# A change to a kernel

A Trainium2 kernel in raw Bass. Each change is traced through the code before it is run; then its result is given, and at the end why.

## The inputs

From the reference program:

~~~python
D_MODEL = 1024
BATCH = 1
SEQ = 256
DEPTH = 2
HEAD_DIM = 64
ROT_DIM = HEAD_DIM // 4
ROPE_THETA = 500000.0
NORM_EPS = 1e-6
NEG_INF = -1e30
MOBA_HEADS = 8
MOBA_BLOCK = 256
MOBA_TOPK = 3
MOBA_Q_CHUNK = 32
NSA_HEADS = 8
NSA_KV_HEADS = 2
NSA_GROUP = NSA_HEADS // NSA_KV_HEADS
NSA_CMP_LEN = 32
NSA_CMP_STRIDE = 16
NSA_CMP_HIDDEN = 256
NSA_SEL_BLOCK = 64
NSA_SEL_TOPK = 16
NSA_WINDOW = 512
NSA_Q_CHUNK = 32
NSA_FORCE = 1e4
DIFF_HEADS = 8
DIFF_QK_DIM = HEAD_DIM
DIFF_V_DIM = 2 * HEAD_DIM
DIFF_Q_CHUNK = 128
FFN_HIDDEN = -(-8 * D_MODEL // (3 * 256)) * 256
MOBA_W = MOBA_HEADS * HEAD_DIM
NSA_Q_W = NSA_HEADS * HEAD_DIM
NSA_KV_W = 3 * 2 * NSA_KV_HEADS * HEAD_DIM
NSA_GATE_W = 3 * NSA_HEADS
SPARSE_IN = 3 * MOBA_W + NSA_Q_W + NSA_KV_W + NSA_GATE_W
SPARSE_SPLITS = [MOBA_W, 2 * MOBA_W, 3 * MOBA_W, 3 * MOBA_W + NSA_Q_W, 3 * MOBA_W + NSA_Q_W + NSA_KV_W]
SPARSE_OUT = MOBA_W + NSA_Q_W
DIFF_OUT = DIFF_HEADS * DIFF_V_DIM
GRID_W = 64
CTX_LEN = 256
def setup_inputs(seed=0):
    out = dict(first_inputs(seed))
    for name, value in second_inputs(seed + 1).items():
        if name != "x":
            out[name + "_2"] = value
    return out
def setup_inputs(seed=0):
    import zlib
    import numpy as np
    out = dict(_drawn_inputs(seed))
    spreads = {}
    factors = {'attn_norm': 4.057,
     'moba_q_norm': 8.0,
     'moba_k_norm': 8.0,
     'nsa_q_norm': 8.0,
     'nsa_k_norm': 8.0,
     'nsa_cmp_pos': 7.296,
     'diff_q_norm': 8.0,
     'diff_k_norm': 8.0,
     'diff_out_norm': 5.885,
     'ctx_2': 4.216,
     'norm_g_2': 4.592,
     'pool_scale_2': 8.0,
     'attn_q_g_2': 28.529,
     'attn_k_g_2': 27.093,
     'final_g_2': 8.243}
    for name, (base, spread) in spreads.items():
        noise = np.random.default_rng([zlib.crc32(name.encode()), seed]).standard_normal(out[name].shape)
        drawn = base * np.exp(spread * noise) if base else spread * noise
        out[name] = __import__('jax').numpy.asarray(drawn.astype(out[name].dtype))
    for name, factor in factors.items():
        out[name] = (out[name] * factor).astype(out[name].dtype)
    return out
~~~

## The kernel

This version passes the check below. Parts that the changes do not touch are left out, as marked.

~~~python
from contextlib import ExitStack
import numpy as np
import concourse.bass as bass
from concourse import mybir
F32 = mybir.dt.float32
F32R = mybir.dt.float32r
BF16 = mybir.dt.bfloat16
I32 = mybir.dt.int32
ALU = mybir.AluOpType
ACT = mybir.ActivationFunctionType
AX = mybir.AxisListType.X
P = 128
D = 1024
S = 256
TT = S // P
KT = D // P
# ... lines 17 to 78 left out
def build(nc, x, c, positions, ada_w, ada_b, attn_norm, ffn_norm, ffn_w_gate, ffn_w_up, ffn_w_down,
# ... lines 80 to 85 left out
    with stack:
# ... lines 87 to 93 left out
        res = sb("res", [P, 2, TT, D])
# ... lines 95 to 102 left out
        ring = sb("ring", [P, 2, 2048])
        modrow = sb("modrow", [P, 6, 256])
        gate_b = sb("gate_b", [P, D])
# ... lines 106 to 161 left out
        final_g = wk(8192, D)
# ... lines 163 to 173 left out
        kvc = wk(0, 2048).rearrange("p (t n) -> p t n", t=TT)
# ... lines 175 to 193 left out
        seg("down0", "down", [rows_of(ffn_w_down[0])], 11)
# ... lines 195 to 197 left out
        seg("up1", "pair", [rows_of(ffn_w_gate[1]), rows_of(ffn_w_up[1])], 22)
        seg("down1", "down", [rows_of(ffn_w_down[1])], 11)
        for s_ in range(2):
            seg(f"pool{s_}", "pool", [pool_w_2[0]], 1)
            seg(f"up2{s_}", "up", [rows_of(mlp_w1_2[0])], 16)
            seg(f"down2{s_}", "down", [rows_of(mlp_w2_2[0])], 16)
        seg("kvc", "row", [QKV[:, :, 1024:2048]], 4)
# ... lines 205 to 230 left out
        CMP_RAW = by_name["out0"]["base"]
# ... lines 232 to 237 left out
            return raw_full[raw_at(u) % 4], 16 * (raw_at(u) // 4 + 1)
        tile0_done, quarter_done = sem("tile0_done"), sem("quarter_done")
        raw_full = [sem(f"raw_full{j}") for j in range(4)]
        hi_ready, lo_ready, unit_done = sem("hi_ready"), sem("lo_ready"), sem("unit_done")
        hid_base, n_ = {}, 2
        for s_ in segs:
            if s_["kind"] in ("pair", "up"):
                tag = s_["name"][2:]
                hid_base[tag] = n_
                n_ += s_["count"] // 2 if s_["kind"] == "pair" else s_["count"]
        hid_done, hact_done, hid_sum = sem("hid_done"), sem("hact_done"), sem("hid_sum")
        sum_base, n_ = {}, 0
        for s_ in segs:
            if s_["kind"] in ("pair", "up"):
                sum_base[s_["name"][2:]] = n_
                n_ += s_["count"]
        def hidden_banks(i):
            b = HIDDEN_BANKS[i % 3]
            return ps[:, b:b + 2, :].rearrange("p f (a n) -> p f n a", a=2)
        VECTORS = 24
        RING_UNITS = 4 * VECTORS
        adaw = [ada_w[0], ada_w[1], ada_w_2[0], ada_w_2[1]]
        adab = [ada_b[0:1], ada_b[1:2], ada_b_2[0:1], ada_b_2[1:2]]
        w1c = nsa_cmp_w1[0].rearrange("s l d e -> s (l d) e").rearrange("s (k p) e -> s p k e", p=P)
        def ring_at(g, j):
# ... lines 263 to 272 stand in the diff
        ring_used = sem("ring_used")
        mod_rows, ada_turn, mod_ready, bias_landed = sem("mod_rows"), sem("ada_turn"), sem("mod_ready"), sem("bias_landed")
        x_full = [sem("x_full0"), sem("x_full1")]
# ... lines 276 to 283 stand in the diff
            last_use[slot] = r
        def ring_view(r):
            kind, n = ring_slot[r]
            if kind == "early":
                return wk((r - EARLY.start) * 2048, 2048)
            return wk(8192 + 2048 * n, 2048) if kind == "x" else ring[:, n, :]
        def ring_landed(r):
            kind, n = ring_slot[r]
            return {"early": early_full, "x": x_full, "ring": ring_full}[kind][n], 16 * slot_use[r]
        def ring_dma(eng, r):
            if r >= RING_UNITS:
                return
            a, b = ring_unit(r)
            if slot_before[r] >= 0:
                eng.wait_ge(ring_used, slot_before[r] + 1)
            dst = ring_view(r)
            l, v = a // 6, a % 6
            at = v * D
            src = adaw[l][2 * b * P:(2 * b + 2) * P, :].rearrange("(k p) n -> p k n", p=P)[:, :, at:at + D]
            dst = dst.rearrange("p (k n) -> p k n", k=2)
            eng.dma_start(dst, src).then_inc(ring_landed(r)[0], 16)
        def ring_wait(eng, r):
            eng.wait_ge(*ring_landed(r))
        PANEL_KIND = ["rows"] * 3 + ["res", "res"] + ["rows"] * 3 + ["res", "res"] + ["res"] * 4 + ["rows"] * 3 + ["res", "res"]
        act_emptied, dve_emptied = sem("act_emptied"), sem("dve_emptied")
# ... lines 309 to 312 left out
        PANEL_SEGS = ["in0_2", "in0_0", "in0_1", "out0", "down0", "in1_0", "in1_1", "in1_2", "out1", "down1",
                      "pool0", "down20", "pool1", "down21", "kvc", "q3", "kvl", "out3", "down3"]
        panel_end = [by_name[n_]["base"] + by_name[n_]["count"] for n_ in PANEL_SEGS]
        gate_psum, gate_copied = sem("gate_psum"), sem("gate_copied")
        NORMS = [(0, 0, 0), (0, 0, 1), (0, 1, 0), (0, 1, 1), (0, 2, 0), (0, 2, 1), (1, 2, 0), (1, 2, 1),
                 (1, 3, 0), (0, 3, 0), (0, 3, 1)]
        RESIDUALS_BEFORE = [0, 1, 2, 3, 4, 5, 6, 7, 8, 8, 9, 10]
        GATES = [(0, 0, 0), (0, 0, 1), (1, 0, 0), (1, 0, 1), (2, 0, 0), (2, 0, 1), (2, 1, 0), (2, 1, 1), (3, 0, 0), (3, 0, 1)]
# ... lines 321 to 325 left out
        def q_groups(stage):
            if stage == 0:
                def src(r, t):
                    if r < 8:
                        return r0[:, t, r * P:(r + 1) * P]
                    if r < 12:
                        return r0[:, t, 1536 + (r - 8) * P:1536 + (r - 7) * P]
                    y, g = {12: (2, 0), 13: (2, 1), 14: (3, 0), 15: (3, 1), 16: (0, 0), 17: (0, 1), 18: (1, 0), 19: (1, 1)}[r]
                    return kd0[:, t, y, g, :]
                order = (8, 9, 6, 7, 0, 1, 2, 3, 4, 5)
                return [([src(r, t) for r in (2 * g, 2 * g + 1) for t in range(TT)], qt0[:, 2 * g:2 * g + 2, :]) for g in order]
            if stage == 1:
                return [([r1[:, t, r * P:(r + 1) * P] for r in (2 * g, 2 * g + 1) for t in range(TT)],
                         qt1[:, 2 * g:2 * g + 2, :]) for g in range(8)]
            q = [([q3[:, t, r * P:(r + 1) * P] for r in (2 * g, 2 * g + 1) for t in range(TT)],
                  qt3[:, 2 * g:2 * g + 2, :]) for g in range(4)]
            k = [([src[:, t, h * P:(h + 1) * P] for src in (kvc, kvl) for t in range(TT)], kt3[:, h, :]) for h in range(4)]
            return q + k
        class Att:
            pass
        def att(stage):
            a = Att()
            a.n = stage
            a.scores, a.negmax, a.exps = sem(f"a{stage}_scores"), sem(f"a{stage}_negmax"), sem(f"a{stage}_exps")
            a.turned, a.pT, a.pv = sem(f"a{stage}_turned"), sem(f"a{stage}_pT"), sem(f"a{stage}_pv")
            a.taken, a.mixed = sem(f"a{stage}_taken"), sem(f"a{stage}_mixed")
            a.steps = {0: 12, 1: 8, 3: 8}[stage]
# ... lines 353 to 359 stand in the diff
            if stage == 1:
                a.mix = wk(base, 2 * a.width).rearrange("p (b m n) -> p b m n", b=2, m=1)
                base += 2 * a.width
            a.pt = wk(base, 2 * a.maps * a.width).rearrange("p (b m n) -> p b m n", b=2, m=a.maps)
            a.scale = float(HD2 if stage == 3 else HD) ** -0.5
            return a
        ATT = {n: att(n) for n in (0, 1, 3)}
        out_rows = {0: r0, 1: r1, 3: q3}
        HEADS = [(0, 2), (0, 0), (0, 1), (1, 0), (1, 1), (3, 0), (3, 1), (3, 2)]
        head_squares = sem("head_squares")
        def heads_of(layer, n):
            if layer == 0:
                if n == 0:
                    views = [r0[:, t, 0:1024].rearrange("p (a b d) -> p a b d", a=2, b=8) for t in range(TT)]
                elif n == 1:
                    views = [r0[:, t, 1536:2048].rearrange("p (a b d) -> p a b d", a=1, b=8) for t in range(TT)]
                else:
                    views = [r0[:, t, 2048:2816].rearrange("p (a z b d) -> p a z b d", a=3, z=2, b=2)[:, :, 0] for t in range(TT)]
                lo, hi = ((0, 2), (2, 3), (3, 6))[n]
                at = 14384 if n == 1 else 7728
                return views, HD, [wk(at + (512 if n == 1 else 1024) * t, 512 if n == 1 else 1024) for t in range(TT)], gains[:, lo:hi, :], IN0_ORDER.index(n)
            if layer == 1:
                views = [r1[:, t, 1024 * n:1024 * n + 1024].rearrange("p (a b d) -> p a b d", a=1, b=16) for t in range(TT)]
                return views, HD, [wk(6144 + 2048 * t, 1024) for t in range(TT)], gains[:, 6 + n:7 + n, :], 5 + n
            rows, gn, nh = ((kvc, 1, 4), (q3, 0, 8), (kvl, 1, 4))[n]
# ... lines 385 to 391 left out
        def _(sp):
# ... lines 393 to 416 left out
            def compression_dma(j):
                before = CMP_RAW + j - 4
                sp.wait_ge(lo_ready, 2 * (before + 1))
                slot = (CMP_RAW + j) % 4
                dst = wraw[:, slot, :].rearrange("p (k e) -> p k e", k=8)
                sp.dma_start(dst, w1c[j % 2][:, (j // 2) * 8:(j // 2 + 1) * 8, :]).then_inc(raw_full[slot], 16)
# ... lines 423 to 446 left out
            sp.dma_start(final_g, final_g_2.rearrange("(a n) -> a n", a=1).to_broadcast([P, D])).then_inc(sem("final_landed"), 16)
# ... lines 448 to 453 left out
        @block.scalar
        def _(act):
            chained = [0]
            chain = sem("act_chain")
            ring_next = [0]
            step_no = [0]
            panel_no = [0]
            norm_no = [0]
            gate_no = [0]
            def link(ins):
                chained[0] += 1
                ins.then_inc(chain, 1)
                act.wait_ge(chain, chained[0])
            def ring_fill(upto):
                while ring_next[0] < min(upto, RING_UNITS):
                    ring_dma(act, ring_next[0])
                    ring_next[0] += 1
            def ada_step(n=1):
                for _ in range(n):
                    g, j = STEP_PLAN[step_no[0]]
                    step_no[0] += 1
                    ring_fill(ring_at(g, j) + 3)
            def bias(l):
                for strm in range(2 if l >= 2 else 1):
# ... lines 478 to 485 stand in the diff
                if u >= 2:
                    act.wait_ge(unit_done, u - 1)
                if s_["kind"] == "down":
                    act.wait_ge(hid_done, hid_base[s_["name"][4:]] + i + 1)
                    at = 512 * i
                    nc.scalar.activation(act_hi[:, u % 2, :], hid[:, at:at + 512], ACT.Copy)
                w = unit_width(s_)
                for h in range(2):
                    part = slice(h * w // 2, (h + 1) * w // 2)
                    nc.scalar.activation(whi[:, u % 2, part], raw_view(u)[:, part], ACT.Copy).then_inc(hi_ready, 1)
            def split_unit(u):
                if u < UNITS:
                    s_ = seg_of(u)
                    split_weights(s_, u - s_["base"])
            def hidden_out(s_, i):
                u = s_["base"] + i
                tag = s_["name"][2:]
                if s_["kind"] == "pair":
                    if i % 2:
                        return
                    n = i // 2
                    act.wait_ge(hid_sum, sum_base[tag] + i + 1)
                    nc.scalar.activation(hbuf[:, n % 2, :], hbuf[:, n % 2, :], ACT.Silu).then_inc(hact_done, 1)
                else:
# ... lines 510 to 515 left out
            def stream(name, hold_last=False):
                s_ = by_name[name]
                if s_["kind"] == "down":
                    act.wait_ge(hid_done, hid_base[name[4:]] + s_["count"])
                first, many, off = STREAM_PLAN.get(name, (0, 0, 0))
                fill_at, fill_to = BESIDE_FILL.get(name, (-1, 0))
                for i in range(s_["count"]):
                    if i < s_["count"] - 2:
                        split_unit(s_["base"] + i + 2)
                    if s_["kind"] != "down":
                        hidden_out(s_, i)
                    if i == s_["count"] - 2 or i == s_["count"] - 1 and not hold_last:
                        split_unit(s_["base"] + i + 2)
                    if 0 <= i - off < 4 * many:
                        ring_fill(ring_at(first, i - off) + 3)
                    if i == fill_at:
                        ring_fill(fill_to)
# ... lines 533 to 538 left out
            def row_segment(name, hold_last=True, ada=False, heads=None, beside=None, own=False):
                s_ = by_name[name]
                for i in range(s_["count"]):
                    if ada:
                        ada_step()
                    if not (hold_last and i == s_["count"] - 1) and not (own and i >= s_["count"] - 2):
                        split_unit(s_["base"] + i + 2)
                    if i == 0 and heads is not None:
                        square_heads(*heads)
                    if beside is not None:
                        beside(i)
# ... lines 550 to 559 left out
            def norm_rows():
                n = norm_no[0]
                norm_no[0] += 1
                strm = NORMS[n][0] if n < len(NORMS) else 0
# ... lines 564 to 568 left out
                for t in range(TT):
                    for h in range(2):
                        if n > 0:
                            act.wait_ge(sem("res_ready"), 4 * RESIDUALS_BEFORE[n] - 3 + 2 * t + h)
                        nc.scalar.activation(junk[:, 2 * t + h, :], res[:, strm, t, 512 * h:512 * h + 512], ACT.Square, scale=1.0 / 32.0,
                                             accum_out=sums[:, n % 2, t, h:h + 1]).then_inc(sem("squares"), 1)
            def norm_columns():
                n = norm_no[0] - 1
                strm, l, f = NORMS[n]
                for b in (1, 3):
# ... lines 579 to 581 left out
                    for k in (2 * b, 2 * b + 1):
                        shift = 0.0 if n in PLAIN else modT[:, l, strm, f, 0, k:k + 1]
                        ins = nc.scalar.activation(full[:, k, :], ps[:, T_BANKS[n][b], (k % 2) * S:(k % 2 + 1) * S], ACT.Identity,
                                                   bias=shift, scale=modA[:, l, strm, f, k:k + 1])
# ... lines 586 to 606 left out
            def attention(stage, beside=None):
# ... lines 608 to 638 left out
                for i in range(a.steps + a.lag + 1):
# ... lines 640 to 643 left out
                    if i < a.ada:
                        ada_step()
                    if beside is not None:
                        beside(i)
# ... lines 648 to 651 left out
            ring_fill(1)
            act.wait_ge(sem("small_params"), 128)
            ring_fill(8)
# ... lines 655 to 669 left out
            row_segment("in0_2", ada=True)
# ... lines 671 to 673 left out
            row_segment("in0_0", heads=(0, 2), ada=True)
# ... lines 675 to 689 left out
            row_segment("in0_1", heads=(0, 0), beside=doubled_keys, ada=True, own=True)
# ... lines 691 to 699 left out
                ins = nc.scalar.activation(hidr[32 * s_:32 * s_ + 30, :], ps[32 * s_:32 * s_ + 30, LINK_BANK, 0:256], ACT.Silu)
            ins.then_inc(sem("cmp_silu"), 1)
            turns(0, 8, 10)
            def compression(i):
                if i == 4:
                    act.wait_ge(sem("cmp_shift"), 1)
                    nc.scalar.activation(cmp_s, cmp_s, ACT.Exp, scale=float(HD) ** -0.5).then_inc(sem("cmp_exp"), 1)
                if i in (8, 10):
                    split_unit(by_name["out0"]["base"] + (i - 8) // 2)
            attention(0, beside=compression)
            out_turn(0)
            row_segment("out0", ada=True)
            next_panel()
            norm(spread_gate=True)
            bias(1)
            held_split("out0")
            stream("up0")
            stream("down0", hold_last=True)
            next_panel()
            norm()
            held_split("down0")
            for n in range(3):
                row_segment(f"in1_{n}", heads=(1, n - 1) if n else None, beside=(lambda i: ring_fill(38) if i == 1 else None) if n == 0 else None)
                panel_rows(r1, 1024 * n, 1024)
                next_panel()
# ... lines 725 to 730 stand in the diff
            out_turn(1)
            def next_vector(i):
                if i == 1:
                    act.wait_ge(ATT[1].taken, ATT[1].steps)
                    ring_fill(52)
            row_segment("out1", beside=next_vector)
            next_panel()
            norm(spread_gate=True)
            bias(2)
            held_split("out1")
            stream("up1")
            stream("down1", hold_last=True)
            next_panel()
            for s_ in range(2):
                act.wait_ge(unit_done, panel_end[9 if s_ == 0 else 11])
                act.dma_start(wk(0, 2048), pool_mats).then_inc(sem("pool_landed"), 16)
                act.dma_start(wk(2048, D), pool_scale_2[0:1].to_broadcast([P, D])).then_inc(sem("pool_landed"), 16)
# ... lines 748 to 782 stand in the diff
            out_turn(3)
            row_segment("out3")
            next_panel()
            norm(spread_gate=True)
            held_split("out3")
            stream("up3")
            stream("down3")
            next_panel()
            norm_rows()
        @block.vector
        def _(dve):
            chained = [0]
            chain = sem("dve_chain")
            step_no = [0]
            panel_no = [0]
            norm_no = [0]
            gate_no = [0]
            def link(ins):
                chained[0] += 1
                ins.then_inc(chain, 1)
                dve.wait_ge(chain, chained[0])
            def vector_out(g):
# ... lines 805 to 813 stand in the diff
            def ada_step(n=1):
                for _ in range(n):
                    g, j = STEP_PLAN[step_no[0]]
                    step_no[0] += 1
                    if j == 3:
                        vector_out(g)
            def columns(l, f):
                dve.wait_ge(ada_turn, 2 * l + f + 1)
                for strm in range(2 if l >= 2 else 1):
                    src = ps[:, ADA_BANK, :].rearrange("p (w q j r) -> p w q j r", w=2, q=2, r=32)[:, :, :, :, strm]
                    for w in range(2):
                        dst = modT[:, l, strm, f, w, :].rearrange("p (j q) -> p q j", q=2)
                        ins = nc.vector.tensor_copy(dst, src[:, w])
                link(ins)
                g = 16 * f + 8 * l if l < 2 else 32 + (l - 2) * 16 + 8 * f
                for strm in range(2 if l >= 2 else 1):
                    ins = nc.vector.scalar_tensor_tensor(out=modA[:, l, strm, f, :], in0=modT[:, l, strm, f, 1, :], scalar=1.0,
                                                         in1=paramT[:, g:g + 8], op0=ALU.add, op1=ALU.mult)
                ins.then_inc(mod_ready, 1)
                dve.wait_ge(mod_ready, 2 * l + f + 1)
            def split_weights(s_, i):
                u = s_["base"] + i
                dve.wait_ge(hi_ready, 2 * u + 1)
                if s_["kind"] == "down":
# ... lines 838 to 868 left out
            def stream(name, hold_last=False, beside=None):
                s_ = by_name[name]
                first, many, off = STREAM_PLAN.get(name, (0, 0, 0))
                for i in range(s_["count"]):
                    if i < s_["count"] - 2:
                        split_unit(s_["base"] + i + 2)
                    hidden_out(s_, i)
                    if i == s_["count"] - 2 or i == s_["count"] - 1 and not hold_last:
                        split_unit(s_["base"] + i + 2)
                    if 0 <= i - off < 4 * many and (i - off) % 4 == 3:
                        vector_out(first + (i - off) // 4)
                    if beside is not None:
                        beside(i)
            def row_segment(name, hold_last=True, ada=False, heads=None, own=False):
                s_ = by_name[name]
                for i in range(s_["count"]):
                    if ada:
                        ada_step()
                    if not (hold_last and i == s_["count"] - 1) and not (own and i >= s_["count"] - 2):
                        split_unit(s_["base"] + i + 2)
                    if heads is not None:
                        heads(i)
# ... lines 891 to 899 left out
            def residual(strm):
# ... lines 901 to 913 left out
                for t in range(TT):
                    for h in range(2):
# ... lines 916 to 922 left out
                        nc.vector.tensor_tensor(res[:, strm, t, cols], res[:, strm, t, cols], tmp[:, t, cols], ALU.add).then_inc(sem("res_ready"), 1)
# ... lines 924 to 933 left out
            def norm_rows():
                n = norm_no[0]
                norm_no[0] += 1
                strm = NORMS[n][0] if n < len(NORMS) else 0
# ... lines 938 to 943 left out
                if n < len(NORMS):
                    for h in range(2):
                        for t in range(TT):
                            cols = slice(512 * h, 512 * h + 512)
                            nc.vector.tensor_scalar(xn[:, t, cols], res[:, strm, t, cols], rstat[:, t:t + 1], None, ALU.mult).then_inc(sem("xn_ready"), 1)
            def norm_columns():
                n = norm_no[0] - 1
                strm, l, f = NORMS[n]
# ... lines 952 to 957 left out
                def modulated(k):
                    src = ps[:, T_BANKS[n][k // 2], (k % 2) * S:(k % 2 + 1) * S]
                    if n in PLAIN:
                        return nc.vector.tensor_scalar(full[:, k, :], src, modA[:, l, strm, f, k:k + 1], None, ALU.mult)
                    return nc.vector.tensor_scalar(full[:, k, :], src, modA[:, l, strm, f, k:k + 1], modT[:, l, strm, f, 0, k:k + 1], ALU.mult, ALU.add)
# ... lines 963 to 1027 left out
            def attention(stage, beside=None):
# ... lines 1029 to 1100 left out
                for i in range(a.steps + a.lag + 1):
# ... lines 1102 to 1107 left out
                    if i < a.ada:
                        ada_step()
                    if beside is not None:
                        beside(i)
# ... lines 1112 to 1121 left out
            nc.vector.memset(modrow[:, :, :], 0.0).then_inc(sem("modrow_zero"), 1)
# ... lines 1123 to 1156 left out
            columns(0, 0)
# ... lines 1158 to 1170 left out
            row_segment("in0_2", ada=True)
            panel_rows(r0, 2048, 792)
            held_split("in0_2")
            row_segment("in0_0", ada=True, heads=lambda i: heads0(2, range(i, min(i + 1, 3))))
# ... lines 1175 to 1178 left out
            row_segment("in0_1", ada=True, heads=lambda i: heads0(0, (i,)), own=True)
# ... lines 1180 to 1254 left out
            attention(0, beside=compression)
            out_turn(0)
            row_segment("out0", ada=True)
            residual(0)
            columns(0, 1)
            norm()
            held_split("out0")
            stream("up0")
            columns(1, 0)
            stream("down0", hold_last=True)
            residual(0)
            norm()
            held_split("down0")
# ... lines 1268 to 1272 left out
            for n in range(3):
                row_segment(f"in1_{n}", heads=(lambda i: heads1(n - 1, i) if i < 3 else None) if n else (lambda i: vector_out(8) if i == 0 else None))
# ... lines 1275 to 1288 left out
            held_split("in1_2")
            turns(1)
            attention(1)
            n = TT * ATT[1].steps
            link(nc.vector.tensor_scalar(stat[:, 0:n], stat[:, 0:n], 1.0 / HD2, EPS, ALU.mult, ALU.add))
            rsqrt(n)
            for h in range(ATT[1].steps):
                for t in range(TT):
                    o = r1[:, t, h * P:(h + 1) * P]
                    ins = nc.vector.scalar_tensor_tensor(out=o, in0=o, scalar=rstat[:, TT * h + t:TT * h + t + 1], in1=gain_o[:, :], op0=ALU.mult, op1=ALU.mult)
                if h % 2 == 1:
                    ins.then_inc(sem("rows1"), 1)
            out_turn(1)
            def second_norm(i):
                if i == 0:
                    vector_out(11)
                if i == 2:
                    columns(1, 1)
            row_segment("out1", heads=second_norm)
            residual(0)
            norm()
            held_split("out1")
            stream("up1", beside=lambda i: vector_out(12) if i == 1 else None)
            columns(2, 0)
            stream("down1", hold_last=True, beside=lambda i: columns(2, 1) if i == 6 else None)
            residual(0)
# ... lines 1315 to 1332 stand in the diff
            acos = [const("ax_cos").rearrange("p (t a b d) -> p t a b d", t=TT, a=1, b=2)[:, t] for t in range(TT)]
            asin = [const("ax_sin").rearrange("p (t a b d) -> p t a b d", t=TT, a=1, b=2)[:, t] for t in range(TT)]
            rot3 = [wk(8192 + 2048 * t, 2048) for t in range(TT)]
            def heads3(n, parts):
                views = head_norm(3, n, parts)
                if n > 0 and 3 in parts:
                    nh = views[0].shape[2]
                    rows = q3 if n == 1 else kvl
# ... lines 1341 to 1348 stand in the diff
                    held_split(name)
# ... lines 1350 to 1356 stand in the diff
            columns(3, 1)
            out_turn(3)
            row_segment("out3")
            residual(0)
            norm()
            held_split("out3")
            stream("up3")
            stream("down3")
            residual(0)
            norm_rows()
            dve.wait_ge(sem("final_landed"), 16)
            for t in range(TT):
                for h in range(2):
                    cols = slice(512 * h, 512 * h + 512)
                    nc.vector.scalar_tensor_tensor(out=xn[:, t, cols], in0=res[:, 0, t, cols], scalar=rstat[:, t:t + 1], in1=final_g[:, cols],
                                                   op0=ALU.mult, op1=ALU.mult).then_inc(sem("out_ready"), 1)
        @block.tensor
        def _(pe):
            mm = nc.tensor.matmul
            step_no = [0]
            panel_no = [0]
            norm_no = [0]
            gate_no = [0]
            bank7 = [None]
# ... lines 1381 to 1391 left out
            def vector_unit(g, j):
# ... lines 1393 to 1398 left out
                for kk in range(2):
                    kt = 2 * j + kk
                    for c_ in range(4):
                        ins = mm(ps[32 * c_:32 * c_ + 32, ADA_BANK, 0:256], cpad[:, 0 if g < 12 else 1, kt, :],
                                 ring_view(r)[:, kk * D + 256 * c_:kk * D + 256 * (c_ + 1)], start=(kt == 0), stop=(kt == KT - 1))
                ins.then_inc(ring_used, 1)
            def ada_step(n=1):
                for _ in range(n):
                    g, j = STEP_PLAN[step_no[0]]
                    step_no[0] += 1
                    vector_unit(g, j)
            def columns(l, f, done):
                pe.wait_ge(mod_rows, done)
                bank7_wait()
                for w in range(2):
                    for q in range(2):
                        ins = nc.tensor.transpose(ps[:, ADA_BANK, (2 * w + q) * P:(2 * w + q + 1) * P], modrow[:, 3 * f + w, q * P:(q + 1) * P], ident)
                ins.then_inc(ada_turn, 1)
                bank7[0] = (mod_ready, 2 * l + f + 1)
# ... lines 1418 to 1436 left out
            def vector_units(g, first, last):
                for j in range(first, last):
                    vector_unit(g, j)
            def row_segment(name, ada=False, beside=None):
                s_ = by_name[name]
                n = panel_no[0]
                panel_no[0] += 1
                w = s_["width"]
                for i in range(4):
                    u = s_["base"] + i
                    if ada:
                        ada_step()
                    if beside is not None:
                        beside(i)
                    res_kind = PANEL_KIND[n] == "res"
                    for t, h, kk in BY_TILE if i == 0 or i == 3 and not res_kind else BY_QUARTER if i == 3 else BY_K:
                        k = 2 * i + kk
                        if t == 0 and h == 0:
                            fed_wait(k)
                            unit_wait(u, kk)
                        if k == 0 and h == 0:
                            emptied(n, t)
                        wd = min(512, w - 512 * h)
                        c0 = kk * w + 512 * h
                        ins = three(ps[:, D_BANKS[2 * t + h], 0:wd], hT_hi[:, k, t * P:(t + 1) * P], hT_lo[:, k, t * P:(t + 1) * P],
                                    whi[:, u % 2, c0:c0 + wd], wlo[:, u % 2, c0:c0 + wd], k == 0, k == KT - 1)
                        if k == KT - 1 and res_kind and (t, h) != (1, 1):
                            ins.then_inc(quarter_done, 1)
                        if k == KT - 1 and not res_kind and (t, h) == (0, 1):
                            ins.then_inc(tile0_done, 1)
                    ins.then_inc(unit_done, 1)
                fed[0] = None
# ... lines 1469 to 1493 left out
            def down_segment(name, beside=None):
# ... lines 1495 to 1517 left out
                for i in range(s_["count"]):
# ... lines 1519 to 1521 left out
                    if beside is not None:
                        beside(i)
            def norm():
                n = norm_no[0]
                norm_no[0] += 1
                strm = NORMS[n][0]
# ... lines 1528 to 1548 left out
            def gate():
                l, strm, f = GATES[gate_no[0]]
# ... lines 1551 to 1558 left out
                for h in range(2):
                    for c_ in range(2):
                        j = 2 * h + c_
                        sl = const("sel1" if strm else "sel0")
                        if c_:
                            pe.wait_ge(sem("gate_half"), gate_no[0] * 2 - 1 + h)
                        ins = mm(ps[:, D_BANKS[h], 256 * c_:256 * (c_ + 1)], sl[32 * j:32 * j + 32, :], modrow[32 * j:32 * j + 32, 2 + 3 * f, :],
                                 start=True, stop=True)
                        ins.then_inc(gate_psum if c_ else sem("gate_half"), 1)
                if pooled:
                    gate_out[0] = (sem("pool_gate"), 2 * strm + 2)
# ... lines 1570 to 1588 left out
            def attention(stage, beside=None):
# ... lines 1590 to 1636 left out
                def values(i):
# ... lines 1638 to 1640 left out
                    if stage == 3:
                        vcol = 512 + (i // 2) * P
                        v = [kvc[:, 0, vcol:vcol + P], kvc[:, 1, vcol:vcol + P], kvl[:, 0, vcol:vcol + P], kvl[:, 1, vcol:vcol + P]]
# ... lines 1644 to 1657 left out
                for i in range(a.steps + a.lag + 1):
# ... lines 1659 to 1664 left out
                    if i < a.ada:
                        ada_step()
                    if beside is not None:
                        beside(i)
# ... lines 1669 to 1688 left out
            columns(0, 0, 2)
            row_segment("in0_2", ada=True)
            row_segment("in0_0", ada=True)
            row_segment("in0_1", ada=True)
# ... lines 1693 to 1752 left out
            attention(0, beside=compression)
            pe.wait_ge(sem("cmp_taken"), 2)
            out_turn(0)
            row_segment("out0", ada=True)
            columns(0, 1, 6)
            gate()
            norm()
            up_segment("up0")
            columns(1, 0, 8)
            down_segment("down0")
            vector_units(8, 0, 4)
            norm()
            for n in range(3):
                row_segment(f"in1_{n}")
            vector_units(9, 0, 2)
            gate()
            idle_products(IDLE_BANK, IDLE_HEADS[1])
            pe.wait_ge(sem("heads1"), 1)
            turns(1)
            turned(1)
            attention(1)
            vector_units(11, 2, 4)
            out_turn(1)
            row_segment("out1", beside=lambda i: columns(1, 1, 12) if i == 2 else None)
            vector_units(12, 0, 2)
            gate()
            vector_units(12, 2, 4)
            norm()
            up_segment("up1")
# ... lines 1782 to 1791 stand in the diff
                n = panel_no[0]
                panel_no[0] += 1
                unit_wait(u, 1)
                for t in range(TT):
                    emptied(n, t)
                    for g in range(4):
                        for kk in range(2):
                            k = 2 * g + kk
                            if t == 0:
                                fed_wait(k)
                            ins = three(ps[:, D_BANKS[2 * t + g // 2], (g % 2) * 256:(g % 2 + 1) * 256], hT_hi[:, k, t * P:(t + 1) * P], hT_lo[:, k, t * P:(t + 1) * P],
                                        whi[:, u % 2, k * 256:(k + 1) * 256], wlo[:, u % 2, k * 256:(k + 1) * 256], kk == 0, kk == 1)
# ... lines 1804 to 1827 stand in the diff
            turned(3)
            attention(3)
            columns(3, 1, 24)
            out_turn(3)
            row_segment("out3")
            gate()
            norm()
            up_segment("up3")
            down_segment("down3")
_INS = ["x", "c", "positions", "ada_w", "ada_b", "attn_norm", "ffn_norm", "ffn_w_gate", "ffn_w_up", "ffn_w_down", "sp_w_in",
        "sp_w_out", "moba_q_norm", "moba_k_norm", "nsa_q_norm", "nsa_k_norm", "nsa_cmp_pos", "nsa_cmp_w1", "nsa_cmp_w2",
        "diff_w_in", "diff_w_out", "diff_q_norm", "diff_k_norm", "diff_lambda", "diff_out_norm", "c_2", "ctx_2", "c_ctx_2",
        "ada_w_2", "ada_b_2", "norm_g_2", "mlp_w1_2", "mlp_w2_2", "pool_w_2", "pool_scale_2", "attn_w_qkv_2", "attn_w_o_2",
        "attn_q_g_2", "attn_k_g_2", "final_g_2"]
def kernel(**inputs):
    import numpy as _np
    import concourse.bacc as _bacc
    from concourse import mybir as _mybir
    from concourse.bass_utils import run_bass_kernel_spmd as _run
    nc = _bacc.Bacc("TRN2", target_bir_lowering=False, num_devices=1, dynamic_dma_scratch_size=1024)
    arrays, args = {}, []
    consts, pool_mats = shape_constants()
    for name, a in [(n, _np.ascontiguousarray(inputs[n])) for n in _INS] + [("consts", consts), ("pool_mats", pool_mats)]:
        arrays[f"in_{name}_dram"] = a
        args.append(nc.dram_tensor(f"in_{name}_dram", a.shape, _mybir.dt.from_np(a.dtype), kind="ExternalInput").ap())
    args.append(nc.dram_tensor("out_0_dram", (1, S, D), F32, kind="ExternalOutput").ap())
# ... lines 1854 to 1856 left out
~~~

## The check

Each version is built for the chip and then run in the instruction-level simulator with its race detector on. The run must end, and the outputs must be finite and agree with the reference within bounds. A version can fail by a data race, a semaphore race, a deadlock, NaN or inf, wrong values, a read of memory that it has not written, or a refusal by the build. The simulator fills memory that was never written with NaN and refuses most reads of bytes that still belong to an earlier tile.

## Change 1, to the kernel above

~~~diff
--- before.py
+++ after.py
@@ -263,10 +263,11 @@
             return 4 * g + j
         def ring_unit(r):
             return r // 4, r % 4
-        STEP_PLAN = [(g, j) for g in range(6) for j in range(4)] + [(9, 2), (9, 3)] + [(10, j) for j in range(4)] + [(11, 0), (11, 1)]
+        STEP_PLAN = [(g, j) for g in range(6) for j in range(4)] + [(9, 2), (9, 3)] + [(10, j) for j in range(4)] + [(11, 0), (11, 1)] \
+            + [(22, 2), (22, 3)] + [(23, j) for j in range(4)]
         STREAM_PLAN = {"up0": (6, 2, 0), "up1": (13, 3, 2), "down1": (16, 1, 0)}
-        BESIDE_FILL = {"down0": (2, 36), "down1": (5, 72), "up20": (2, 80), "up21": (2, 88), "up1": (0, 54)}
-        FOUR_SLOTS = (8, 12, 17, 18, 19, 20, 21, 22)
+        BESIDE_FILL = {"down0": (2, 36), "down1": (5, 72), "up20": (2, 78), "up21": (2, 84), "up1": (0, 54)}
+        WORK_SLOTS = {34: 0, 35: 1, 50: 0, 51: 1, 70: 0, 71: 1, 76: 0, 77: 1, 82: 0, 83: 1}
         EARLY = range(2, 8)
         ring_full = [sem("ring_full0"), sem("ring_full1")]
         early_full = {r: sem(f"early_full{r}") for r in EARLY}
@@ -276,8 +277,7 @@
         ring_slot, slot_use, slot_before = [], [], []
         last_use = {}
         for r in range(RING_UNITS):
-            g, j = r // 4, r % 4
-            slot = ("early", r) if r in EARLY else ("x", j - 2) if g in FOUR_SLOTS and j >= 2 else ("ring", r % 2)
+            slot = ("early", r) if r in EARLY else ("x", WORK_SLOTS[r]) if r in WORK_SLOTS else ("ring", r % 2)
             ring_slot.append(slot)
             slot_before.append(last_use.get(slot, -1))
             slot_use.append(sum(1 for s_ in ring_slot if s_ == slot))
@@ -353,7 +353,7 @@
             a.width = 512 if stage == 3 else 384
             a.maps = 1 if stage == 1 else 2
             a.lag = 2 if stage == 1 else 1
-            a.ada = {0: 0, 1: 8, 3: 0}[stage]
+            a.ada = {0: 0, 1: 8, 3: 6}[stage]
             base = {0: 12848, 1: 10240, 3: 10240}[stage]
             a.p = wk(base, 4 * a.width).rearrange("p (b m n) -> p b m n", b=2, m=2)
             base += 4 * a.width
@@ -478,8 +478,8 @@
                     act.dma_start(modrow[strm:P:32, :, :], adab[l].rearrange("a (v j n) -> (a j) v n", v=6, j=4)).then_inc(bias_landed, 16)
             def bias_last(slots):
                 for strm in range(2):
-                    for v in slots:
-                        act.dma_start(modrow[strm:P:32, v, :], adab[3][:, v * D:(v + 1) * D].rearrange("a (j n) -> (a j) n", j=4)).then_inc(bias_landed, 16)
+                    for v, w in slots:
+                        act.dma_start(modrow[strm:P:32, v:w, :], adab[3][:, v * D:w * D].rearrange("a (v j n) -> (a j) v n", v=w - v, j=4)).then_inc(bias_landed, 16)
             def split_weights(s_, i):
                 u = s_["base"] + i
                 act.wait_ge(*raw_landed(u))
@@ -725,6 +725,7 @@
                 held_split(f"in1_{n}")
             act.wait_ge(sem("lam_sum"), 1)
             nc.scalar.activation(lam_s[:, 2:4], lam_s[:, 0:2], ACT.Exp).then_inc(sem("lam_exp"), 1)
+            ring_fill(40)
             gate()
             turns(1)
             attention(1)
@@ -748,35 +749,35 @@
                 norm()
                 if s_ == 0:
                     held_split("down1")
-                    ring_fill(76)
-                    bias_last((0, 1, 3, 4))
+                    ring_fill(74)
+                    bias_last(((0, 2), (3, 5)))
                 else:
                     held_split("down20")
-                    ring_fill(84)
+                    ring_fill(80)
                 gate_no[0] += 1
                 next_panel()
                 norm(spread_gate=True)
                 split_unit(by_name[f"pool{s_}"]["base"] + 2)
                 if s_ == 1:
-                    bias_last((2, 5))
+                    bias_last(((2, 3), (5, 6)))
                 stream(f"up2{s_}")
                 stream(f"down2{s_}", hold_last=True)
                 next_panel()
             norm()
             held_split("down21")
-            row_segment("kvc", beside=lambda i: ring_fill(92) if i == 1 else None)
+            row_segment("kvc", beside=lambda i: ring_fill(86) if i == 1 else None)
             panel_rows(kvc, 0, 1024)
             next_panel()
             norm()
             held_split("kvc")
             for n, (name, rows) in enumerate((("q3", q3), ("kvl", kvl))):
-                row_segment(name, heads=(3, n), beside=(lambda i: ring_fill(94) if i == 1 else None) if n == 0 else None)
+                row_segment(name, heads=(3, n), beside=(lambda i: ring_fill(88) if i == 1 else None) if n == 0 else None)
                 panel_rows(rows, 0, 1024)
                 next_panel()
                 if name == "kvl":
                     square_heads(3, 2)
                 held_split(name)
-            ring_fill(96)
+            ring_fill(90)
             gate()
             turns(3)
             attention(3)
@@ -805,9 +806,9 @@
                 l, v = g // 6, g % 6
                 dve.wait_ge(ring_used, ring_at(g, 3) + 1)
                 if v == 0:
-                    dve.wait_ge(bias_landed, (16, 32, 64, 192)[l])
+                    dve.wait_ge(bias_landed, (16, 32, 64, 128)[l])
                 if g == 20:
-                    dve.wait_ge(bias_landed, 256)
+                    dve.wait_ge(bias_landed, 192)
                 at = v * 256
                 m = modrow[:, :, :].rearrange("p v n -> p (v n)")[:, at:at + 256]
                 nc.vector.tensor_tensor(m, ps[:, ADA_BANK, 0:256], m, ALU.add).then_inc(mod_rows, 1)
@@ -1315,18 +1316,18 @@
             for s_ in range(2):
                 norm()
                 held_split("down1" if s_ == 0 else "down20")
-                vector_out(17 if s_ == 0 else 19)
+                vector_out(17 if s_ == 0 else 18)
                 residual(s_)
                 norm()
                 split_unit(by_name[f"pool{s_}"]["base"] + 2)
-                stream(f"up2{s_}", beside=lambda i: vector_out(18 if s_ == 0 else 20) if i == 1 else None)
+                stream(f"up2{s_}", beside=lambda i: vector_out(19) if s_ == 1 and i == 1 else None)
                 if s_ == 1:
                     columns(3, 0)
                 stream(f"down2{s_}", hold_last=True)
                 residual(s_)
             norm()
             held_split("down21")
-            row_segment("kvc", heads=lambda i: vector_out(21) if i == 0 else None)
+            row_segment("kvc", heads=lambda i: vector_out(20) if i == 0 else None)
             panel_rows(kvc, 0, 1024)
             norm()
             held_split("kvc")
@@ -1341,8 +1342,6 @@
                     rv = [rows[:, t, 0:nh * P].rearrange("p (a b d) -> p a b d", a=nh, b=2) for t in range(TT)]
                     rotate(rv, acos, asin, [z[:, 0:nh * 256] for z in rot3], 32)
             for n, (name, rows) in enumerate((("q3", q3), ("kvl", kvl))):
-                if n == 0:
-                    vector_out(22)
                 row_segment(name, heads=lambda i: heads3(n, range(i, min(i + 1, 3))))
                 panel_rows(rows, 0, 1024)
                 if name == "q3":
@@ -1350,7 +1349,7 @@
                 heads3(n, (3,))
             heads3(2, range(4))
             nc.vector.memset(mark[:, 1:2], 0.0).then_inc(sem("heads3"), 1)
-            vector_out(23)
+            vector_out(21)
             held_split("kvl")
             turns(3)
             attention(3)
@@ -1782,10 +1781,12 @@
             columns(2, 0, 16)
             down_segment("down1", beside=lambda i: columns(2, 1, 17) if i == 5 else None)
             for strm in range(2):
-                pooled_vector, hidden_vector = (17, 18) if strm == 0 else (19, 20)
-                vector_units(pooled_vector, 0, 4 if strm == 0 else 3)
+                if strm == 0:
+                    vector_units(17, 0, 4)
+                else:
+                    vector_units(18, 2, 4)
+                    vector_units(19, 0, 2)
                 gate()
-                vector_units(pooled_vector, 4 if strm == 0 else 3, 4)
                 norm()
                 s_ = by_name[f"pool{strm}"]
                 u = s_["base"]
@@ -1804,24 +1805,26 @@
                         if (t, g) in ((0, 1), (0, 3), (1, 1)):
                             ins.then_inc(quarter_done, 1)
                 ins.then_inc(unit_done, 1)
-                vector_units(hidden_vector, 0, 3)
+                if strm == 0:
+                    vector_units(18, 0, 2)
+                else:
+                    vector_units(19, 2, 4)
                 gate()
-                vector_units(hidden_vector, 3, 4)
                 norm()
                 up_segment(f"up2{strm}")
                 if strm == 1:
-                    columns(3, 0, 21)
+                    columns(3, 0, 20)
                 down_segment(f"down2{strm}")
-            vector_units(21, 0, 4)
+            vector_units(20, 0, 4)
             norm()
             row_segment("kvc")
-            vector_units(22, 0, 4)
+            vector_units(21, 0, 2)
             norm()
             row_segment("q3")
             row_segment("kvl")
-            vector_units(23, 0, 2)
+            vector_units(21, 2, 4)
             gate()
-            vector_units(23, 2, 4)
+            vector_units(22, 0, 2)
             idle_products(IDLE_BANK, IDLE_HEADS[3])
             pe.wait_ge(sem("heads3"), 1)
             turns(3)
~~~

### Trace

1. Hunks in order.
- STEP_PLAN gains (22,2),(22,3),(23,0..3). BESIDE_FILL targets move. FOUR_SLOTS becomes WORK_SLOTS, so r = 34, 35, 50, 51, 70, 71, 76, 77, 82, 83 use the two `x` slots at wk(8192 + 2048n).
- `ring_slot` follows WORK_SLOTS. `a.ada` for stage 3 goes from 0 to 6.
- `bias_last` takes slot ranges, giving fewer DMAs on `bias_landed`.
- Scalar queue: new `ring_fill(40)`, and other fill targets 74, 80, 86, 88, 90.
- Vector: `bias_landed` thresholds become 128 and 192. `vector_out` calls for 18 to 23 move.
- Tensor: units of vectors 18 to 23 move in ADA_BANK columns 0:256, and `columns(3,0,...)` waits on 20 instead of 21.

2. Bias counts. Before layer 3 the total was 64: one DMA for each of layers 0 and 1, two for layer 2. `bias_last(((0,2),(3,5)))` issues 2 streams × 2 ranges = 4 DMAs, 64 more, total 128. The second call, ((2,3),(5,6)), adds 4 more, total 192. g == 18 waits on 128 and g == 20 on 192. Both are full totals, so no intermediate count is relied on for those bytes. For (0,2) the source slice is v*D:w*D, 2048 values, split v=2, j=4, n=256. It lands on modrow[strm::32, 0:2, :], shape 4 × 2 × 256. Shapes agree.

3. Stage 3 steps. STEP_PLAN had 24 + 2 + 4 + 2 = 32 entries. Rows in0_2, in0_0, in0_1 and out0 consume 16, attention 1 consumes 8, and the remaining 8 lie in left-out lines. Attention 3 takes six: i = 0,1 give (22,2),(22,3); i = 2..5 give (23,0..3). On the vector engine, i = 1 calls vector_out(22) and i = 5 calls vector_out(23). The tensor's `columns(3, 1, 24)` after attention needs 24 outputs, and 0..23 make 24. At i = 2 the tensor starts vector 23, which needs the output of 22, issued in the vector engine's own i = 1. Attention's other waits are left out, so this stays plausible but not closed.

4. Ring supply around the pool segments.
- `ring_fill(74)` in s_ = 0 brings r up to 73, covering (18,0),(18,1).
- BESIDE_FILL up20 to 78 brings 74 and 75 on the ring slots, after 72 and 73 are used. It also brings 76 and 77 on x slots 0 and 1, after 70 and 71 are used.
- On the tensor queue, strm = 1 opens with r = 74, 75, 76, 77, all landed by then. Units 78 and 79 come from `ring_fill(80)` in s_ = 1, which follows the scalar `norm()`. Their consumer, `vector_units(19, 2, 4)`, also follows the tensor `norm()`.

The data supply has no cycle here.

5. Is the half-finished vector 18 safe in ADA_BANK across norm, up20, down20? The tensor writes (18,0),(18,1), then gate, norm, up20, down20, then (18,2),(18,3). A `start` matmul in that bank × quadrant would clear its written bits, as the Trainium skill's PSUM page says. In the passing code vector 18 was complete before that second norm and was read only at up20's i = 1, so the norm did not overwrite the bank. The loop's first norm likewise ran while vector 17, and later 19, awaited its read. Segments up1 and down1 host units in the same bank, so hidden and down banks are elsewhere. The gate and the pool matmuls write D_BANKS. The partial sum survives.

6. Who empties ADA_BANK between vectors 18 and 19? The tensor queue at strm = 1 is now:
`vector_units(18, 2, 4)`, `vector_units(19, 0, 2)`, `gate()`, `norm()`.
Unit (19,0) has kt = 0, so it issues `start=(kt == 0)` into `ps[32 * c_:32 * c_ + 32, ADA_BANK, 0:256]`, the same columns that vector 18 has just completed. The reader of vector 18 is `vector_out(18)`: `tensor_tensor(m, ps[:, ADA_BANK, 0:256], m, ALU.add).then_inc(mod_rows, 1)`. So (19,0) must wait for mod_rows to reach 19. The wait itself lies in lines 1393-1398, left out. Every vector reuses those same 256 columns.

7. Where does the vector engine issue `vector_out(18)`? At s_ = 1 its order is `norm()`, `held_split("down20")`, `vector_out(17 if s_ == 0 else 18)`. No earlier call for 18 remains: up20 now runs `vector_out(19) if s_ == 1 and i == 1`, which does nothing at s_ = 0. So the read of vector 18 sits behind the vector engine's norm.

8. Does that norm depend on the tensor's norm? Its column half reads `src = ps[:, T_BANKS[n][k // 2], ...]`, which the tensor writes from xn in its own `norm()`. Both queues call the first norm of strm = 1 as the same n, and the scalar's `norm_columns` reads the same banks. The tensor's `norm()` is issued after `vector_units(19, 0, 2)`.

The loop, with values:
- mod_rows stands at 18 after vectors 0..17.
- The tensor stops at (19,0) wanting 19.
- The vector engine emits xn, then stops in `norm_columns` for PSUM writes the tensor has not issued.
- `vector_out(18)`, which would raise mod_rows to 19, is behind that stop.

VectorE's queue is strict FIFO, and matmuls start and complete in program order. Neither queue can pass the block.

9. Did the passing schedule contain this cycle? There, 18 was completed before the second norm of strm = 0 and read in up20 at i = 1. Unit (19,0) came at the opening of strm = 1, after that read. Only vector 19 itself was then read behind the norm, with no new vector starting before the norm. The change introduces a completed vector and a new start with no vector-engine release between them ahead of the norm.

10. Later starts. (20,0) follows down21, and vector_out(19) runs at up21's i = 1, so it is free. (21,0) follows kvc, and vector_out(20) is at kvc's i = 0. (22,0) follows (21,3) and the gate; vector_out(21) stands before `turns(3)` and after head work that needs only kvl's panel. `mark`'s heads3 increment precedes it. None of these repeats the cycle.

11. Weighing. Bias counts, shapes, ring slots and the split accumulation hold on the printed lines. The fault is the (18,3) → (19,0) handover at strm = 1. With the bank wait in vector_unit, the tensor and vector queues block each other on every schedule. Were that wait absent, the same place would be a race on ADA_BANK, but in the passing code every vector reuses those same 256 columns, which makes the wait much the likelier. The forecast is a deadlock in the second pooled stream.

Verdict before the run: it deadlocks (chance of passing: 7 in 100).

### Result

The version deadlocked.

~~~text
DeadlockException: Deadlock detected!
simulate(): machine quiescent with 17 timeline(s) still parked — deadlock:
  core 0 I-11550: parked on SemWait { wait: SyncWait { sync_type: semaphore, id: 122, ant_name: Some("mod_rows"), wait_mode: sem_ge_imm, wait_value: Some(19), wait_reg: None }, receive_overhead_ns: 12 }
  core 0 I-14689: parked on SemWait { wait: SyncWait { sync_type: semaphore, id: 96, ant_name: Some("barrier_Pool_Activation_PE_DVE_SP_gather"), wait_mode: sem_ge_imm, wait_value: Some(4), wait_reg: None }, receive_overhead_ns: 8 }
  core 0 I-1823: parked on SemWait { wait: SyncWait { sync_type: semaphore, id: 173, ant_name: Some("xT_psum"), wait_mode: sem_ge_imm, wait_value: Some(26), wait_reg: None }, receive_overhead_ns: 4 }
  core 0 I-360: parked on SemWait { wait: SyncWait { sync_type: semaphore, id: 108, ant_name: Some("lo_ready"), wait_mode: sem_ge_imm, wait_value: Some(266), wait_reg: None }, receive_overhead_ns: 0 }
  core 0 I-4755: parked on SemWait { wait: SyncWait { sync_type: semaphore, id: 130, ant_name: Some("gate_psum"), wait_mode: sem_ge_imm, wait_value: Some(13), wait_reg: None }, receive_overhead_ns: 7 }
[cut]
~~~

## Trying a fix

Steps 6 to 8 found it. `mod_rows` 19 is the tensor queue's wait at unit (19,0); `xT_psum` 26 fits a norm whose PSUM writes are queued behind it. The repair must issue `vector_out(18)` before the second pooled stream's first vector `norm()`, keeping the new placement of the units.

~~~diff
--- before.py
+++ after.py
@@ -1315,7 +1315,10 @@
             residual(0)
             for s_ in range(2):
+                if s_ == 1:
+                    vector_out(18)
                 norm()
                 held_split("down1" if s_ == 0 else "down20")
-                vector_out(17 if s_ == 0 else 18)
+                if s_ == 0:
+                    vector_out(17)
                 residual(s_)
                 norm()
~~~

Units 74 and 75 follow `down20` on the tensor queue and need nothing from the coming norm, so `vector_out(18)` can raise `mod_rows` to 19 before (19,0) needs it. `bias_landed` 128 was issued in the first pooled stream, and `modrow` slot 0 is apart from the gate's slot 2. The main risk is the first use of `ADA_BANK` inside `attention(3)`, whose bank map is left out and which the deadlock hid. Chance of passing: 73 in 100.

The patched version passed the check.

The pass confirms that reading vector 18 ahead of the norm ends the deadlock and that `attention(3)` takes its six steps in the simulator; nothing ran on a chip. It cures the fault, and the change's placement of the units stays. Given up is the overlap of the vector queue's norm rows with units (18,2) and (18,3). The forecast's worry about `ADA_BANK` rested on left-out lines. The printed lines show no second place to mend.

## Why change 1 failed

The rule comes from the code: the reader that frees a bank must not stand behind work that the next writer's queue issues only after that write. Before the change vector 18 was read in up20 at i = 1, well before (19,0), and no new vector started ahead of the read of the one before it. A chip would hang too, since matmuls keep program order and VectorE's queue is strict FIFO; this was not run there.

The trace in hindsight. Steps 6 to 8 decided it, with the right cause and the right value. Step 8's statement that the vector engine stops in `norm_columns` for those PSUM writes is not confirmed: the message also shows a wait for `gate_psum`, and the vector queue may have stopped there, on the tensor's `gate()`. Both lie behind (19,0), so the cycle is the same. Step 8 also says that the scalar's `norm_columns` reads the same banks; its loop is `for b in (1, 3)`, and the vector engine's choice of banks is left out, so the printed lines do not show that. Step 6 rested on left-out lines for the wait inside `vector_unit`; the message settles that it exists. Step 9 holds. Step 3 left stage 3's six ada steps open, and step 10 reasoned about `vector_out(21)` and (22,0) without following the gate's waits, which are partly left out. The patched version keeps both arrangements and ends, so in the simulator neither deadlocks; the same pass supports steps 2, 4 and 5 on bias counts, ring slots and the split sum.

To carry over. When accumulation units for a shared PSUM region are moved across norms or gates, list for each new first unit the call that reads the previous result, and check that this call does not sit behind a step that needs work which the tensor queue issues after that unit.
